# A change to a kernel

A Trainium2 kernel in raw Bass. Each change is traced through the code before it is run; then its result is given, and at the end why.

## The inputs

From the reference program:

~~~python
D_MODEL = 1024
BATCH = 1
SEQ = 2048
DEPTH = 1
PLE_DIM = 256
RWKV_HEADS = 8
RWKV_HEAD_DIM = 64
RWKV_WIDTH = RWKV_HEADS * RWKV_HEAD_DIM
DECAY_LORA = 64
AAA_LORA = 64
MV_LORA = 32
GATE_LORA = 128
LNX_EPS = 64e-5
SWA_Q_HEADS = 8
SWA_KV_HEADS = 2
SWA_HEAD_DIM = 64
SWA_GROUP = SWA_Q_HEADS // SWA_KV_HEADS
SWA_WIDTH = SWA_Q_HEADS * SWA_HEAD_DIM
SWA_KV_WIDTH = SWA_KV_HEADS * SWA_HEAD_DIM
WINDOW = 128
BLOCK = 128
ATTN_SCALE = 1.0 / math.sqrt(SWA_HEAD_DIM)
REL_BUCKETS = 32
REL_MAX_DIST = 128
MIX_WIDTH = RWKV_WIDTH + SWA_WIDTH
D_FF = 4 * D_MODEL
NORM_EPS = 1e-6
RWKV_COLS = 3 * RWKV_WIDTH + DECAY_LORA + AAA_LORA + GATE_LORA
SWA_COLS = SWA_WIDTH + 2 * SWA_KV_WIDTH
IN_COLS = RWKV_COLS + SWA_COLS
kernel_name = "hymba_rwkv7_swa_sink_hybrid"
_drawn_inputs = setup_inputs
def setup_inputs(seed: int = 0) -> dict:
    key = jax.random.key(seed)
    ks = iter(jax.random.split(key, 40))
    f32 = jnp.float32
    def nrm(shape, scale):
        return jax.random.normal(next(ks), shape, f32) * scale
    def gain(shape):
        return 1.0 + nrm(shape, 0.05)
    L, Lm1 = DEPTH, DEPTH - 1
    return {
        "x": nrm((BATCH, SEQ, D_MODEL), 1.0),
        "p": nrm((DEPTH, BATCH, SEQ, PLE_DIM), 1.0),
        "norm_mix_g": gain((L, D_MODEL)),
        "w_in": nrm((L, D_MODEL, IN_COLS), D_MODEL ** -0.5),
        "mu_shift": jax.random.uniform(next(ks), (L, RWKV_COLS), f32),
        "w0": jax.random.uniform(next(ks), (L, RWKV_WIDTH), f32, -5.0, 0.0),
        "w_up": nrm((L, DECAY_LORA, RWKV_WIDTH), 0.1),
        "a0": nrm((L, RWKV_WIDTH), 0.1),
        "a_up": nrm((L, AAA_LORA, RWKV_WIDTH), 0.5 * AAA_LORA ** -0.5),
        "g_up": nrm((L, GATE_LORA, RWKV_WIDTH), GATE_LORA ** -0.5),
        "vres_down": nrm((Lm1, D_MODEL, MV_LORA), D_MODEL ** -0.5),
        "mu_vres": jax.random.uniform(next(ks), (Lm1, MV_LORA), f32),
        "v0": 1.0 + nrm((Lm1, RWKV_WIDTH), 0.1),
        "vres_up": nrm((Lm1, MV_LORA, RWKV_WIDTH), 0.5 * MV_LORA ** -0.5),
        "k_k": 0.85 + nrm((L, RWKV_WIDTH), 0.05),
        "k_a": 1.0 + nrm((L, RWKV_WIDTH), 0.05),
        "r_k": nrm((L, RWKV_HEADS, RWKV_HEAD_DIM), 0.1),
        "lnx_g": gain((L, RWKV_WIDTH)),
        "lnx_b": nrm((L, RWKV_WIDTH), 0.01),
        "sinks": nrm((L, SWA_Q_HEADS), 1.0),
        "rel_bias": nrm((REL_BUCKETS, SWA_Q_HEADS), 0.5),
        "w_out": nrm((L, MIX_WIDTH, D_MODEL), MIX_WIDTH ** -0.5),
        "norm_mlp_g": gain((L, D_MODEL)),
        "w_ff_up": nrm((L, D_MODEL, D_FF), D_MODEL ** -0.5),
        "w_ff_down": nrm((L, D_FF, D_MODEL), D_FF ** -0.5),
        "ple_proj": nrm((L, PLE_DIM, D_MODEL), PLE_DIM ** -0.5),
        "ple_norm_g": gain((L, D_MODEL)),
        "ple_gate": nrm((L, D_MODEL, D_MODEL), D_MODEL ** -0.5),
        "final_norm_g": gain((D_MODEL,)),
    }
def setup_inputs(seed=0):
    import zlib
    import numpy as np
    out = dict(_drawn_inputs(seed))
    spreads = {}
    factors = {'w_up': 3.183,
     'a0': 3.799,
     'k_k': 14.715,
     'k_a': 2.73,
     'lnx_g': 3.455,
     'lnx_b': 30.276,
     'sinks': 8.0,
     'ple_norm_g': 3.36,
     'rel_bias': 3.228}
    for name, (base, spread) in spreads.items():
        noise = np.random.default_rng([zlib.crc32(name.encode()), seed]).standard_normal(out[name].shape)
        drawn = base * np.exp(spread * noise) if base else spread * noise
        out[name] = __import__('jax').numpy.asarray(drawn.astype(out[name].dtype))
    for name, factor in factors.items():
        out[name] = (out[name] * factor).astype(out[name].dtype)
    return out
~~~

## The kernel

This version passes the check below. Parts that the changes do not touch are left out, as marked.

~~~python
from contextlib import ExitStack
import numpy as np
import concourse.bass as bass
from concourse import mybir
F32 = mybir.dt.float32
F32R = mybir.dt.float32r
ALU = mybir.AluOpType
ACT = mybir.ActivationFunctionType
AX = mybir.AxisListType
P = 128
SEQ, D, PLE, FF = 2048, 1024, 256, 4096
DK = D // P
# ... lines 13 to 26 left out
TBK = 512
# ... lines 28 to 73 left out
            continue
        half = BUCKETS // 2
        if d < half:
            b = d
        else:
            b = half + int(np.float32(np.log(np.float32(d) / np.float32(half))) / np.float32(np.log(P / half))
                           * np.float32(BUCKETS - half))
        o[min(b, BUCKETS - 1), m] = 1
    return o
class Marks:
    def __init__(self, sem, steps):
        self.sem, self.steps, self.seen = sem, steps, 0
        self.place = {s: i for i, s in enumerate(steps)}
        assert len(self.place) == len(steps)
    def mark(self, step):
        assert self.steps[self.seen % len(self.steps)] == step, (self.steps[self.seen % len(self.steps)], step)
        self.seen += 1
        return self.sem
    def done(self, n, step):
        return self.sem, n * len(self.steps) + self.place[step] + 1
each = lambda s, a, b: [f"{s}{i}_{j}" for i in range(a) for j in range(b)]
upto = lambda s, n: [f"{s}{i}" for i in range(n)]
NORM_PE = upto("turn", 4)
NORM_DVE = [f"{s}{j}" for j in range(TPB) for s in ("inv", "xn")] + upto("lo", DK)
NORM_ACT = [f"{s}{j}" for j in range(TPB) for s in ("ss", "rms")] + upto("hi", DK)
FIRST_ACT = [f"{s}{j}" for j in range(2) for s in ("ss", "rms")] + upto("hi", DK) + [f"{s}{j}" for j in range(2, TPB) for s in ("ss", "rms")] + ["inv_row"]
FIRST_DVE = upto("lo", DK) + ["inv"] + upto("z", ZT)
PROJ_PE = upto("z", ZT)
PROJ_ACT = upto("copy", ZT)
PROJ_DVE = [f"{s}{f}" for f in range(RWT) for s in ("first", "diff", "zs", "keep")]
MIX_PE = (["lora", "gate", "norm", "beta", "alpha", "kappa"] + upto("score", 4) + ["bonus", "av", "att0", "mz0", "mz1", "att1",
           "mz2", "mz3", "mz4", "q", "b", "pv", "uw",
           "sa0", "grow0", "sa1", "grow1", "y", "out"])
MIX_ACT = ["tanh", "sig_g", "kk_sq", "sw", "av", "p_inc", "p_inv", "p_exc", "gate", "beta_t", "avt",
           "exp0", "esink0", "exp1", "esink1", "att", "y_rms"]
logits_of = lambda n: [f"{s}{n}" for s in ("logit", "max", "top", "neg", "gap")]
probs_of = lambda n: [f"{s}{n}" for s in ("den", "inv", "probs", "pt")]
level_of = lambda l: [f"{s}{l}" for s in ("z", "up", "m")]
MIX_DVE = (["kk_raw", "cum", "ascale", "kk_max", "kk_inv", "cumx", "kmod", "kka", "v_t", "alpha", "beta", "rk", "kappa", "ends", "rho", "alpha_t", "kappa_t"]
           + upto("mask", 4) + ["init", "up0", "m0", "yb", "corner"] + logits_of(0) + level_of(1) + ["v_turn"] + level_of(2) + probs_of(0) + level_of(3) + logits_of(1)
           + level_of(4) + [f"z{LEVELS}", "inv_t", "inv", "xt64", "q"] + probs_of(1)
           + ["b", "wT", "sa0", "grow0", "state0", "sa1", "y_sum", "y_mean", "y", "y_sq", "grow1", "state1", "y_var", "y_inv", "y_norm", "rw", "rw_yb", "rw_gate"])
MIX_STEPS = 26
def per_group(step, tail):
    out = []
    for g in range(HG):
        out += step(g, "up") + (tail if g == HG - 1 else []) + step(g, "down")
    return out
FIN_PE = (each("out", 2, 4) + upto("turn", DK)
          + per_group(lambda g, s: [f"up{g}_{i}" for i in range(8)] if s == "up" else [f"down{g}_{n}_{j}" for n in range(2) for j in range(4)],
                      [])
          + each("ple", 2, 4) + upto("xt", DK) + each("gate", 2, 4))
for _turned, _last in (("turn0", "out1_3"), ("xt0", "ple1_3")):
# ... lines 127 to 137 stand in the diff
FIN_DVE[FIN_DVE.index("h_lo1_0") + 1:FIN_DVE.index("h_lo1_0") + 1] = upto("p_turn", 2)
END_ACT = upto("sum0_", 4) + ["sum1_0", "rms0"] + [f"{s}{j - (s == 'left')}" for j in range(1, 4) for s in ("sum1_", "rms", "left")] + ["left3"]
END_DVE = upto("gained", 4) + ["rest"] + [f"{s}{j}" for j in range(4) for s in ("inv", "right")]
LAST_ACT = upto("fss", 4) + upto("frms", 4)
LAST_DVE = [f"{s}{j}" for j in range(4) for s in ("finv", "fout")]
FIN_CHUNKS = 8 + HG * 16 + 2 + 8
BESIDE_PROJ = (4, 6, 6, 9, 9, 11, 13, 14, 15, 17, 19, 21, 22, 24, 25, 26, 27, 28, 30, 31, 32, 34, 35, 35, 37, 39, 39, 40, 40, 41, 42,
               43, 44, 44, 45, 46, 47, 48, 49, 51, 52, 53, 54, 55, 56, 57, 58, 59, 61, 61, 63, 65, 65, 66, 66, 68, 68, 72, 72, 74,
               75, 77, 78, 79, 80, 81, 82, 83, 84, 84, 85, 85, 86, 87, 88, 88, 90, 91, 91, 92, 92, 93, 95, 97, 97, 98, 99, 101, 103,
               104, 105, 107, 108, 109, 110, 110, 111, 111, 112, 113, 115, 117, 118, 119)
BESIDE_FIN = (0, 2, 2, 3, 3, 6, 6, 8, 11, 13, 19, 23, 25, 27, 29, 30, 32, 33, 34, 35, 36, 37, 39, 39, 41, 41, 42, 42, 42, 46, 46,
              47, 47, 48, 49, 50, 52, 53, 55, 57, 59, 60, 62, 63, 64, 65, 66, 67, 69, 70, 71, 71, 72, 73, 73, 73, 78, 78, 78, 79,
              80, 82, 84, 85, 87, 89, 91, 93, 95, 96, 97, 98, 100, 101, 104, 104, 105, 105, 106, 106, 106, 110, 110, 111, 112,
              112, 113, 115, 116, 119, 121, 123, 127, 129, 132, 132, 133, 136, 137, 142, 145, 147, 148, 153)
def side_by_side(fill, tiles, places):
    assert len(places) == MIX_STEPS * len(tiles)
    given = 0
    for i, place in enumerate(places):
        while given < place:
            next(fill)
            given += 1
        next(tiles[i // MIX_STEPS])
    for t in tiles:
        assert next(t, None) is None
    for _ in fill:
        pass
def one_after_another(*parts):
    for p in parts:
        yield from p
def whole_program(norm, proj, mix, fin):
    for part in (norm(0), proj(0)):
        for _ in part:
            pass
    side_by_side(one_after_another(proj(1), proj(2), proj(3)), [mix(t) for t in range(TPB)], BESIDE_PROJ)
    for b in range(1, BLOCKS):
        side_by_side(fin(b - 1), [mix(t) for t in range(b * TPB, (b + 1) * TPB)], BESIDE_FIN)
    for _ in fin(BLOCKS - 1):
        pass
STAGES = {}
def norm_and_project(nc, x, w_in, params, consts, zT, onehot, rel_bias, skew):
    STAGES["project"] = (w_in, onehot, rel_bias)
def mix_tokens(nc, zT, mixT, params, consts, hrows, sinks, w_up, a_up, g_up, lnx_g, lnx_b, skew, w_out, first_block):
    STAGES["mix"] = (zT, hrows, sinks, w_up, a_up, g_up, lnx_g, lnx_b, skew)
def finish_layer(nc, x, p, mixT, out, params, consts, ple_g, final_g, w_out, w_up, w_down, w_ple, w_gate, first_block):
    w_in, onehot, rel_bias = STAGES["project"]
    zT, hrows, sinks, w_lora, a_lora, g_lora, lnx_g, lnx_b, skew = STAGES["mix"]
    raw_f, stage_f, raw_in_pair, first_in = first_block
    with ExitStack() as ctx:
        sb = lambda n, s, d=F32: ctx.enter_context(nc.sbuf_tensor(n, s, d))
        sem = lambda n: ctx.enter_context(nc.semaphore(n))
        ps = ctx.enter_context(nc.psum_tensor("ps", [P, 8, 512], F32))
        par, con = sb("par", [P, NPV]), sb("con", [P, NCC])
        raw = raw_f[:, :, :, :].rearrange("p s k f -> p (s k f)").rearrange("p (r c) -> p r c", r=4)
        w_hi, w_lo = sb("w_hi", [P, 2, 1024], F32R), sb("w_lo", [P, 2, 1024], F32R)
        act_hi, act_lo = sb("act_hi", [P, DK, TBK], F32R), sb("act_lo", [P, DK, TBK], F32R)
        h_hi, h_lo = sb("h_hi", [P, DK, TBK], F32R), sb("h_lo", [P, DK, TBK], F32R)
        e, xr = stage_f, sb("x", [P, TPB, D])
        tmp = sb("tmp", [P, 2, 512])
# ... lines 196 to 244 left out
        hT = ((h_hi, h_lo), (act_hi, act_lo))
        norm_bank = lambda b, k: 2 + k % 2 if b else k
        turn_bank = lambda k: (0, 1, 2, 3, 0, 1, 2, 0)[k]
        up_bank = lambda g, i: (i + 3) % 4 if g == 0 else i % 4
        last_up = lambda g, bank: 4 + (bank + 1) % 4 if g == 0 else 4 + bank
# ... lines 250 to 266 left out
        fin_pe, fin_act, fin_dve = Marks(sem("fin_pe"), FIN_PE), Marks(sem("fin_act"), FIN_ACT), Marks(sem("fin_dve"), FIN_DVE)
        end_act, end_dve = Marks(sem("end_act"), END_ACT), Marks(sem("end_dve"), END_DVE)
        last_act, last_dve = Marks(sem("last_act"), LAST_ACT), Marks(sem("last_dve"), LAST_DVE)
        h_act, h_dve = Marks(sem("h_act"), upto("hi", 4)), Marks(sem("h_dve"), upto("lo", 4))
# ... lines 271 to 297 left out
        with nc.Block() as block:
            @block.sync
            def _(sp):
# ... lines 301 to 342 left out
                def load_h(b):
                    sp.wait_ge(rw_stored, 16 * TPB * (b + 1))
                    sp.wait_ge(att_stored, 16 * TPB * (b + 1))
                    sp.wait_ge(*(fin_pe.done(b - 1, f"down{HG - 1}_1_3") if b else proj_pe.done(2, f"z{ZT - 1}")))
                    sp.dma_start(h_lo[:, :, :].bitcast(F32), mixT[:, :, b * TBK:(b + 1) * TBK].rearrange("k p t -> p k t")).then_inc(h_in, 16)
# ... lines 348 to 354 left out
                def proj(b):
                    for f in range(ZT):
# ... lines 357 to 361 left out
                        sp.dma_start(zT[f, :, PADC + b * TBK:PADC + (b + 1) * TBK], tmp[:, f % 2, :]).then_inc(z_stored[f % 2], 16)
# ... lines 363 to 453 left out
            def _(pe):
# ... lines 455 to 700 left out
                def fin(b):
# ... lines 702 to 707 left out
                    def by_tokens(s, hi, lo, k0, j, first, final, name, opens):
# ... lines 709 to 716 left out
                        if final:
                            mm.then_inc(fin_pe.mark(name), 1)
                    def turn(name, low, k):
# ... lines 720 to 722 left out
                            mm = T.transpose(ps[:, turn_bank(k), j * P:(j + 1) * P], xr[:, j, k * P:(k + 1) * P], ident)
                        mm.then_inc(fin_pe.mark(f"{name}{k}"), 1)
                    for n in range(2):
                        for c in range(4):
                            s = chunk()
                            if n == 0:
                                pe.wait_ge(*h_dve.done(b, f"lo{c}"))
                            for j in range(4):
                                if c == 0:
                                    if n:
                                        done(fin_dve, f"out_add0_{j}")
                                    elif b:
                                        pe.wait_ge(*fin_act.done(b - 1, f"sig1_{j}"))
                                    else:
                                        pe.wait_ge(*(z_copied(BLOCKS - 1, ZT - 2 + j) if j < 2 else normed(BLOCKS - 1, f"lo{DK - 1}")))
                                if n == 1 and c == 3 and j == 3:
                                    done(fin_dve, "out_add1_0")
                                    turn("turn", "lo", 0)
                                by_tokens(s, h_hi, h_lo, 2 * c, j, c == 0, c == 3, f"out{n}_{j}", j == 0)
                                if j % 2:
                                    yield
                    def up_half(s, g, i, half):
                        bank = up_bank(g, i)
                        for k in range(4 * half, 4 * half + 4):
                            if g == 0 and i == 0:
                                done(fin_dve, f"lo{k if half else 3}")
                            wh, wl = (w[:, s, k * P:(k + 1) * P] for w in (w_hi, w_lo))
                            mm = T.matmul(ps[:, bank, :], wh, act_hi[:, k, :], start=(k == 0), stop=False)
                            if k == 0:
                                mm.then_inc(w_used, 1)
                            T.matmul(ps[:, bank, :], wh, act_lo[:, k, :], start=False, stop=False)
                            mm = T.matmul(ps[:, bank, :], wl, act_hi[:, k, :], start=False, stop=(k == DK - 1))
                        if half:
                            mm.then_inc(fin_pe.mark(f"up{g}_{i}"), 1)
                    for r in range(4):
                        if r < 2:
                            for k in (2 * r, 2 * r + 1) if r else (1,):
                                done(fin_dve, f"out_add1_{k}")
                                turn("turn", "lo", k)
                        elif r == 2:
                            turn("turn", "lo", 4)
                            turn("turn", "lo", 5)
                        else:
                            turn("turn", "lo", 6)
                            first_chunk = chunk()
                            up_half(first_chunk, 0, 0, 0)
                            turn("turn", "lo", 7)
                        yield
                    for g in range(HG):
                        for i in range(8):
                            s = chunk() if g or i else first_chunk
                            if g == 0 and 1 <= i < 4:
                                done(fin_dve, ("lo7", "lo5", "lo6")[i - 1])
# ... lines 776 to 782 stand in the diff
                            up_half(s, g, i, 1)
                            yield
                        for n in range(2):
                            for c in range(4):
                                s = chunk()
                                if n == 0:
                                    done(fin_dve, f"h_lo{g}_{2 * c + 1}")
                                for j in range(4):
                                    if c == 0:
# ... lines 792 to 798 stand in the diff
                    for n in range(2):
                        s = chunk()
                        if n == 0:
                            done(fin_dve, "p_lo1")
                        for j in range(4):
                            done(*((fin_act, f"e_copy0_{j}") if n else (fin_dve, f"down_add{HG - 1}_1_{j}")))
                            if n and j == 3:
                                done(fin_act, "e_copy1_0")
                                turn("xt", "x2_lo", 0)
                            by_tokens(s, act_hi, act_lo, 6, j, True, True, f"ple{n}_{j}", j == 0)
                            if j % 2:
                                yield
                    for r in range(4):
                        if r < 2:
                            for k in (2 * r, 2 * r + 1) if r else (1,):
                                done(fin_act, f"e_copy1_{k}")
                                turn("xt", "x2_lo", k)
                        elif r == 2:
                            turn("xt", "x2_lo", 4)
                            turn("xt", "x2_lo", 5)
                        else:
                            turn("xt", "x2_lo", 6)
                            first_chunk = chunk()
                            done(fin_dve, "x2_lo3")
                            by_tokens(first_chunk, act_hi, act_lo, 0, 3, True, False, "", True)
                            turn("xt", "x2_lo", 7)
                        yield
                    for n in range(2):
                        for c in range(4):
                            s = chunk() if n or c else first_chunk
                            for at_j, j in enumerate(range(4) if n or c else (1, 2, 0)):
                                if c == 0:
                                    done(*((fin_act, f"sig0_{j}") if n else (fin_dve, f"x2_lo{(7, 5, 6)[j]}")))
                                by_tokens(s, act_hi, act_lo, 2 * c, j, c == 0, c == 3, f"gate{n}_{j}", j == 0 and (n or c))
                                if at_j % 2:
                                    yield
                            if n == 0 and c == 0:
                                yield
                whole_program(norm, proj, mix, fin)
            @block.scalar
            def _(act):
                S = nc.scalar
                def high(n, freed=None):
                    if n > LAST_CHUNK:
                        return
                    act.wait_ge(raw_in[n % 4], landed[n])
                    if freed:
                        act.wait_ge(*freed)
                    elif n >= 2:
                        act.wait_ge(w_used, n)
                    S.activation(w_hi[:, n % 2, :], raw[:, n % 4, :], ACT.Copy).then_inc(w_hi_done, 1)
                def norm_sums(b, j):
                    marks, n = (norm_act, b - 1) if b else (first_act, 0)
# ... lines 852 to 856 left out
                    S.activation(e[:, j, :], xr[:, j, :], ACT.Square, accum_out=stat[:, 0, j:j + 1]).then_inc(marks.mark(f"ss{j}"), 1)
                    act.wait_ge(*marks.done(n, f"ss{j}"))
                    S.activation(stat[:, 0, j:j + 1], stat[:, 0, j:j + 1], ACT.Sqrt, scale=1.0 / D, bias=eps[:, 0:1]).then_inc(
                        marks.mark(f"rms{j}"), 1)
                def norm_high(b, r):
                    act.wait_ge(*norm_pe.done(b, f"turn{r}"))
                    for k in (2 * r, 2 * r + 1):
                        S.activation(hT[b % 2][0][:, k, :], ps[:, norm_bank(b, k), :], ACT.Copy, scale=gain_of[0][:, k:k + 1]).then_inc(
                            (norm_act if b else first_act).mark(f"hi{k}"), 1)
                def split_mix(b, c):
                    if c == 0:
                        act.wait_ge(h_in, 16 * (b + 1))
                    S.activation(h_hi[:, 2 * c:2 * c + 2, :], h_lo[:, 2 * c:2 * c + 2, :].bitcast(F32), ACT.Copy).then_inc(h_act.mark(f"hi{c}"), 1)
# ... lines 870 to 878 left out
                def bias_rows(f):
                    if f == 1:
                        act.wait_ge(ext_ps, 1)
                        S.activation(ext, ps[0:HEADS, M0, 0:EXT], ACT.Copy).then_inc(ext_sb, 1)
# ... lines 883 to 892 left out
                def copy_z(b, f):
# ... lines 894 to 897 left out
                    else:
                        act.wait_ge(z_stored[f % 2], 16 * (b * (ZT // 2) + f // 2))
                        dst = tmp[:, f % 2, :]
                    S.activation(dst, ps[:, f % 2, :], ACT.Copy).then_inc(proj_act.mark(f"copy{f}"), 1)
                def proj(b):
                    for f in range(ZT):
                        high(proj_chunk(b, f) + 1)
                        yield
                        if b == 0 and f == 0:
# ... lines 907 to 909 left out
                            S.activation(row0, ps[:, 2, :], ACT.Copy).then_inc(first_act.mark("inv_row"), 1)
# ... lines 911 to 926 left out
                def mix(t):
# ... lines 928 to 931 left out
                    def exps(r):
                        after(mix_dve, f"gap{r}")
                        for i in range(4):
                            o = S.activation(logit[:, i, :], logit[:, i, :], ACT.Exp, bias=neg[:, i:i + 1], accum_out=den[:, i:i + 1])
                        o.then_inc(mix_act.mark(f"exp{r}"), 1)
                        S.activation(esink[:, :], gap[:, :], ACT.Exp).then_inc(mix_act.mark(f"esink{r}"), 1)
                    def copy(step, dst, src, made):
                        after(mix_pe, made)
                        S.activation(dst, src, ACT.Copy).then_inc(mix_act.mark(step), 1)
                    for step in range(MIX_STEPS):
                        if step == 0:
                            act.wait_ge(rw_in, 16 * (t + 1))
                            S.activation(zs[0:HD, 12, :], zs[0:HD, 12, :], ACT.Tanh).then_inc(mix_act.mark("tanh"), 1)
                            S.activation(zs[:, 13, :], zs[:, 13, :], ACT.Sigmoid).then_inc(mix_act.mark("sig_g"), 1)
                            after(mix_dve, "kk_raw")
                            S.activation(work[:, T1, :], work[:, KK, :], ACT.Square).then_inc(mix_act.mark("kk_sq"), 1)
                        if step == 1:
                            after(mix_pe, "lora")
                            for name, dst, bank, base in (("sw", SW, M3, "w0"), ("av", AV, M0, "a0")):
                                for f in range(PAIRS):
                                    o = S.activation(four(dst)[:, f, :], ps[:, bank, f * P:(f + 1) * P], ACT.Sigmoid, bias=col(base)[:, f:f + 1])
                                o.then_inc(mix_act.mark(name), 1)
                        if step == 3:
                            after(mix_dve, "cum")
                            S.activation(pp[:, 1, :, :], four(CUM), ACT.Exp, scale=-DECAY).then_inc(mix_act.mark("p_inc"), 1)
                            S.activation(four(PINV), four(CUM), ACT.Exp, scale=DECAY).then_inc(mix_act.mark("p_inv"), 1)
# ... lines 958 to 960 left out
                            S.activation(pp[:, 0, :, :], four(SW), ACT.Exp, scale=-DECAY).then_inc(mix_act.mark("p_exc"), 1)
# ... lines 962 to 966 left out
                        if step == 8:
                            after(mix_pe, "av")
                            of_head = avt.rearrange("p (f a v) -> p a f v", a=2, v=HD)
                            S.activation(of_head[:, 0], ps[:, M0, 0:PAIRS * HD].rearrange("p (f v) -> p f v", f=PAIRS), ACT.Copy)
                            for c in range(2):
                                o = S.activation(of_head[tok64(c), 1], ps[held64(c, 1), M3, 0:PAIRS * HD].rearrange("p (f v) -> p f v", f=PAIRS), ACT.Copy)
                            o.then_inc(mix_act.mark("avt"), 1)
                        if step in (9, 12):
                            exps(step // 12)
                        if step == 16:
                            copy("att", attT.rearrange("p j (i t) -> p i j t", i=P // SUB),
                                 ps[:, M0:M0 + P // SUB, 0:P].rearrange("p i (j t) -> p i j t", j=PAIRS), "pv")
                        if step == 22:
                            after(mix_dve, "y_var")
                            S.activation(yvar[:, :], yvar[:, :], ACT.Sqrt, scale=1.0 / HD, bias=lnx_eps[:, 0:1]).then_inc(mix_act.mark("y_rms"), 1)
                        yield
                def fin(b):
                    done = lambda marks, step: act.wait_ge(*marks.done(b, step))
                    at = 0
                    def chunk(freed=None):
                        nonlocal at
                        high(fin_chunk(b, at) + 1, freed)
                        at += 1
                    def sums(n, j):
                        done(fin_dve, f"out_add{n}_{j}")
                        if n or j:
                            done(fin_act, f"ss{(4 * n + j - 1) // 4}_{(j - 1) % 4}")
                        S.activation(tmp[:, 0, :], xr[:, j, n * 512:(n + 1) * 512], ACT.Square, accum_out=stat[:, 4 + n, j:j + 1]).then_inc(
                            fin_act.mark(f"ss{n}_{j}"), 1)
                    for i in range(8):
                        chunk()
                        yield
                        if b and i in (1, 2):
                            last_sums(b - 1, i - 1)
                        if i in (4, 5):
                            if b == 0:
                                for s in range(2):
                                    act.wait_ge(z_stored[s], 16 * (ZT // 2) * BLOCKS)
                            for j in (2 * i - 8, 2 * i - 7):
                                sums(0, j)
                        if i == 7:
                            for j in range(3):
                                sums(1, j)
                        yield
                    for r in range(4):
                        if r == 2:
                            sums(1, 3)
                        if r == 3:
                            chunk(fin_pe.done(b, "out1_3"))
                        for k in (2 * r, 2 * r + 1):
                            done(fin_pe, f"turn{k}")
                            S.activation(act_hi[:, k, :], ps[:, turn_bank(k), :], ACT.Copy, scale=gain_of[1][:, k:k + 1]).then_inc(fin_act.mark(f"hi{k}"), 1)
                        yield
                    done(fin_dve, "ss")
                    S.activation(stat[:, 5, :], stat[:, 4, :], ACT.Sqrt, scale=1.0 / D, bias=eps[:, 0:1]).then_inc(fin_act.mark("rms"), 1)
                    for g in range(HG):
                        for i in range(8):
                            if g or i:
                                chunk()
# ... lines 1026 to 1036 stand in the diff
                        if g == HG - 1:
                            done(fin_dve, "p_turn1")
                            done(fin_pe, f"up{g}_7")
                            for k in range(2):
                                S.activation(act_hi[:, 6 + k, :], pT[:, k, :], ACT.Copy).then_inc(fin_act.mark(f"p_hi{k}"), 1)
                        for i in range(8):
                            chunk()
                            yield
                            yield
                    def x2_high(k):
                        done(fin_pe, f"xt{k}")
                        S.activation(act_hi[:, k, :], ps[:, turn_bank(k), :], ACT.Copy).then_inc(fin_act.mark(f"x2_hi{k}"), 1)
                    for n in range(2):
                        chunk()
                        yield
                        for j in range(4):
                            if n and j == 3:
                                x2_high(0)
                            done(fin_pe, f"ple{n}_{j}")
                            S.activation(e[:, j, n * 512:(n + 1) * 512], ps[:, j, :], ACT.Copy).then_inc(fin_act.mark(f"e_copy{n}_{j}"), 1)
                        yield
                    for r in range(4):
                        if r == 3:
                            chunk(fin_pe.done(b, "ple1_3"))
                        for k in (2 * r, 2 * r + 1) if r else (1,):
                            x2_high(k)
                        yield
                    for i in range(8):
                        if i:
                            chunk()
                        yield
                        if i == 0:
                            for j in range(4):
                                done(fin_act, f"ess{j - 1}" if j else "e_copy1_3")
                                S.activation(junk, e[:, j, :], ACT.Square, accum_out=stat[:, 2, j:j + 1]).then_inc(fin_act.mark(f"ess{j}"), 1)
                            for j in range(4):
                                done(fin_act, f"ess{j}")
                                S.activation(stat[:, 2, j:j + 1], stat[:, 2, j:j + 1], ACT.Sqrt, scale=1.0 / D, bias=eps[:, 0:1]).then_inc(
                                    fin_act.mark(f"erms{j}"), 1)
                        if b < BLOCKS - 1 and i in (4, 5):
                            split_mix(b + 1, 2 * (i - 4))
                            split_mix(b + 1, 2 * (i - 4) + 1)
                        if b == BLOCKS - 1 and i == 5:
                            for j in range(TPB):
                                end_sum(j, 0)
                        if i % 4 == 3:
                            n = i // 4
                            for j in range(4):
                                done(fin_pe, f"gate{n}_{j}")
                                if n or j >= 2:
                                    done(fin_dve, f"gmul{n if j >= 2 else n - 1}_{(j + 2) % 4}")
                                S.activation(tmp[:, j % 2, :], ps[:, j, :], ACT.Sigmoid).then_inc(fin_act.mark(f"sig{n}_{j}"), 1)
                        yield
                junk = tmp[:, :, :].rearrange("p a t -> p (a t)")
                def end_sum(j, n):
                    act.wait_ge(*fin_dve.done(BLOCKS - 1, f"x_add{n}_{j}"))
                    S.activation(work[:, 4 * n + j, :] if 4 * n + j < 7 else kappa_t[:, :], e[:, j, n * 512:(n + 1) * 512], ACT.Square,
                                 accum_out=stat[:, 3 + n, j:j + 1]).then_inc(end_act.mark(f"sum{n}_{j}"), 1)
                def end_left(j):
                    act.wait_ge(*end_dve.done(0, f"inv{j}"))
                    act.wait_ge(*end_dve.done(0, f"gained{j}"))
                    S.activation(e[:, j, 0:512], xr[:, j, 0:512], ACT.Copy, scale=stat[:, 3, j:j + 1]).then_inc(end_act.mark(f"left{j}"), 1)
                def last_sum(b, j, to):
                    act.wait_ge(*fin_dve.done(b, f"x_add1_{j}"))
                    S.activation(to, e[:, j, :], ACT.Square, accum_out=stat[:, 3, j:j + 1]).then_inc(last_act.mark(f"fss{j}"), 1)
                def last_rms(b, j):
                    act.wait_ge(*last_act.done(b, f"fss{j}"))
                    S.activation(stat[:, 3, j:j + 1], stat[:, 3, j:j + 1], ACT.Sqrt, scale=1.0 / D, bias=eps[:, 0:1]).then_inc(
# ... lines 1105 to 1124 left out
                S.activation(stat[:, 3, 0:1], eps[:, :], ACT.Sqrt)
                whole_program(norm, proj, mix, fin)
                for j in range(TPB):
# ... lines 1128 to 1130 left out
                    S.activation(stat[:, 3, j:j + 1], stat[:, 4, j:j + 1], ACT.Sqrt, scale=1.0 / D, bias=stat[:, 5, j:j + 1]).then_inc(
# ... lines 1132 to 1146 left out
            def _(dve):
# ... lines 1148 to 1164 left out
                def split_mix(b, c):
                    dve.wait_ge(*h_act.done(b, f"hi{c}"))
                    part = slice(2 * c, 2 * c + 2)
                    V.tensor_tensor(h_lo[:, part, :], h_lo[:, part, :].bitcast(F32), h_hi[:, part, :].bitcast(F32),
# ... lines 1169 to 1176 left out
                def proj(b):
                    for f in range(ZT):
# ... lines 1179 to 1186 left out
                        if b == 0:
# ... lines 1188 to 1192 left out
                            else:
                                dve.wait_ge(z_stored[f % 2], 16 * (f // 2))
                                dst = tmp[:, f % 2, :]
                            V.tensor_tensor(dst, ps[:, f % 2, :], row0, ALU.mult).then_inc(first_dve.mark(f"z{f}"), 1)
                        if f < RWT:
# ... lines 1198 to 1209 left out
                            V.tensor_tensor(tmp[:, f % 2, :], before, now, ALU.subtract).then_inc(proj_dve.mark(f"diff{f}"), 1)
                            dve.wait_ge(*proj_dve.done(b, f"diff{f}"))
                            V.scalar_tensor_tensor(tmp[:, f % 2, :], tmp[:, f % 2, :], col("mu")[:, f:f + 1], now, ALU.mult, ALU.add).then_inc(
# ... lines 1213 to 1221 left out
                def mix(t):
# ... lines 1223 to 1278 left out
                    for step in range(MIX_STEPS):
# ... lines 1280 to 1344 left out
                        if 8 <= step < 8 + LEVELS:
# ... lines 1346 to 1351 left out
                            V.tensor_tensor(xx[:, 0, :, :], xx[:, 1, :, :],
                                            cst("level_mask")[:, l * SUB:(l + 1) * SUB].unsqueeze(1).broadcast_to([P, HEADS, SUB]),
                                            ALU.mult).then_inc(mix_dve.mark(f"up{l}"), 1)
                            own(f"up{l}")
# ... lines 1356 to 1438 left out
                        if step == 23:
                            after(mix_act, "y_rms")
                            V.reciprocal(yvar[:, :], yvar[:, :]).then_inc(mix_dve.mark("y_inv"), 1)
                            own("y_inv")
                            V.tensor_tensor(y3, y3, over(yvar[:, :], HD), ALU.mult).then_inc(mix_dve.mark("y_norm"), 1)
                        if step == 24:
                            after(mix_pe, "out")
                            dve.wait_ge(rw_stored, 16 * t) if t else None
                            for f in range(PAIRS):
                                o = V.tensor_scalar(rw[:, f, :], ps[:, M0, f * P:(f + 1) * P], ln[:, 0, f:f + 1], ln[:, 1, f:f + 1], ALU.mult, ALU.add)
                            o.then_inc(mix_dve.mark("rw"), 1)
                            own("rw")
                            V.tensor_tensor(rw[:, :, :], rw[:, :, :], yb[:, :, :], ALU.add).then_inc(mix_dve.mark("rw_yb"), 1)
                            own("rw_yb")
                            after(mix_act, "gate")
                            V.tensor_tensor(rw[:, :, :], rw[:, :, :], gate[:, :, :], ALU.mult).then_inc(mix_dve.mark("rw_gate"), 1)
                        yield
                def fin(b):
                    done = lambda marks, step: dve.wait_ge(*marks.done(b, step))
                    half = lambda n: slice(n * 512, (n + 1) * 512)
                    at = 0
                    def chunk():
                        nonlocal at
                        low(fin_chunk(b, at) + 1)
                        at += 1
                    for n in range(2):
                        for c in range(4):
                            chunk()
                            yield
                            if c == 3:
                                if n == 0:
                                    dve.wait_ge(x_in, 16 * (b + 1))
                                for j in range(4):
                                    done(fin_pe, f"out{n}_{j}")
                                    V.tensor_tensor(xr[:, j, half(n)], ps[:, j, :], xr[:, j, half(n)], ALU.add).then_inc(fin_dve.mark(f"out_add{n}_{j}"), 1)
                            if b and n and c == 0:
                                for j in range(TPB):
                                    last_scale(b - 1, j)
                            yield
                    for r in range(4):
                        if r == 2:
                            done(fin_act, "ss1_3")
                            V.tensor_tensor(stat[:, 4, :], stat[:, 4, :], stat[:, 5, :], ALU.add).then_inc(fin_dve.mark("ss"), 1)
                        for k in (2 * r, 2 * r + 1):
                            done(fin_act, f"hi{k}")
                            V.scalar_tensor_tensor(act_lo[:, k, :], ps[:, turn_bank(k), :], gain_of[1][:, k:k + 1], act_hi[:, k, :].bitcast(F32),
                                                   ALU.mult, ALU.subtract).then_inc(fin_dve.mark(f"lo{k}"), 1)
                        yield
                    done(fin_act, "rms")
                    V.reciprocal(stat[:, 1, :], stat[:, 5, :]).then_inc(fin_dve.mark("inv"), 1)
                    done(fin_dve, "inv")
                    V.tensor_tensor(stat[:, 4, :], stat[:, 1, :], stat[:, 1, :], ALU.mult).then_inc(fin_dve.mark("inv_sq"), 1)
                    for g in range(HG):
# ... lines 1492 to 1497 stand in the diff
                            if g == 1 and i == 0:
                                dve.wait_ge(p_in, 16 * (P // SUB) * (b + 1))
                                for k in range(2):
                                    V.transpose(pT[:, k, :], pin[:, k, :, :].rearrange("p t d -> p (t d)")).then_inc(fin_dve.mark(f"p_turn{k}"), 1)
                            yield
                        if g == HG - 1:
                            for k in range(2):
                                done(fin_act, f"p_hi{k}")
                                V.tensor_tensor(act_lo[:, 6 + k, :], pT[:, k, :], act_hi[:, 6 + k, :].bitcast(F32), ALU.subtract).then_inc(
                                    fin_dve.mark(f"p_lo{k}"), 1)
                        for n in range(2):
                            for c in range(4):
                                chunk()
                                yield
                                if c == 3:
                                    for j in range(4):
                                        done(fin_pe, f"down{g}_{n}_{j}")
                                        V.scalar_tensor_tensor(xr[:, j, half(n)], ps[:, j, :], stat[:, 4, j:j + 1], xr[:, j, half(n)],
                                                               ALU.mult, ALU.add).then_inc(fin_dve.mark(f"down_add{g}_{n}_{j}"), 1)
                                yield
                    for n in range(2):
                        chunk()
                        yield
                        yield
                    for r in range(4):
                        for k in (2 * r, 2 * r + 1):
                            done(fin_act, f"x2_hi{k}")
                            V.tensor_tensor(act_lo[:, k, :], ps[:, turn_bank(k), :], act_hi[:, k, :].bitcast(F32), ALU.subtract).then_inc(
                                fin_dve.mark(f"x2_lo{k}"), 1)
                        yield
                    for i in range(8):
                        chunk()
                        yield
                        if i == 1:
                            dve.wait_ge(gain_in, 16 * (2 * b + 1))
                            for j in range(4):
                                done(fin_act, f"erms{j}")
                                V.reciprocal(stat[:, 2, j:j + 1], stat[:, 2, j:j + 1]).then_inc(fin_dve.mark(f"einv{j}"), 1)
                                done(fin_dve, f"einv{j}")
                                V.scalar_tensor_tensor(e[:, j, :], e[:, j, :], stat[:, 2, j:j + 1], gain, ALU.mult, ALU.mult).then_inc(
                                    fin_dve.mark(f"e_norm{j}"), 1)
                        if b < BLOCKS - 1 and i in (4, 5):
                            split_mix(b + 1, 2 * (i - 4))
                            split_mix(b + 1, 2 * (i - 4) + 1)
                        if b == BLOCKS - 1 and i == 5:
                            dve.wait_ge(gain_in, 16 * (2 * b + 2))
                            for j in range(4):
                                done(fin_dve, f"x_add0_{j}")
                                V.tensor_tensor(xr[:, j, 0:512], e[:, j, 0:512], gain[:, 0:512], ALU.mult).then_inc(end_dve.mark(f"gained{j}"), 1)
                        if b == BLOCKS - 1 and i == 6:
                            dve.wait_ge(*end_act.done(0, "sum0_3"))
                            V.tensor_scalar(stat[:, 5, :], stat[:, 3, :], 1.0 / D, NORM_EPS, ALU.mult, ALU.add).then_inc(end_dve.mark("rest"), 1)
                        if i % 4 == 3:
                            n = i // 4
                            for j in range(4):
                                done(fin_act, f"sig{n}_{j}")
                                done(fin_dve, f"e_norm{j}")
                                V.tensor_tensor(e[:, j, half(n)], tmp[:, j % 2, :], e[:, j, half(n)], ALU.mult).then_inc(fin_dve.mark(f"gmul{n}_{j}"), 1)
# ... lines 1556 to 1579 left out
def pack(inputs):
# ... lines 1581 to 1586 left out
    up = f("w_ff_up")[0]
    down = f("w_ff_down")[0]
    a = {
# ... lines 1590 to 1599 left out
        "w_ff_up": chunks(up, 2 * HG, 2, 4),
# ... lines 1601 to 1629 left out
~~~

## The check

Each version is built for the chip and then run in the instruction-level simulator with its race detector on. The run must end, and the outputs must be finite and agree with the reference within bounds. A version can fail by a data race, a semaphore race, a deadlock, NaN or inf, wrong values, a read of memory that it has not written, or a refusal by the build. The simulator fills memory that was never written with NaN and refuses most reads of bytes that still belong to an earlier tile. The race detector takes semaphore waits and drains, with what follows from them, as order. Queue order serves between TensorE's matmuls and transposes, except in the row-tile case below; on another engine it does not order a compute instruction's write after an earlier compute instruction's read, whatever the distance. It also counts as data races, when nothing orders them, two engines on one PSUM bank and 32-partition quadrant, reads included; two matmuls from different row tiles of one tiling mode into one bank and quadrant; and two Pool instructions in which different Q7 cores both read or both write the same 16 partitions, the cores being counted from each operand's start partition. A wait on an engine's compute instruction covers its earlier compute instructions. Most reads of SBUF or PSUM bytes last written under another tensor's name are refused, padding included.

## Change 1, to the kernel above

~~~diff
--- before.py
+++ after.py
@@ -127,11 +127,11 @@
     FIN_PE.remove(_turned)
     FIN_PE.insert(FIN_PE.index(_last), _turned)
 FIN_ACT = (upto("ss0_", 4) + upto("ss1_", 3) + upto("hi", 4) + ["ss1_3"] + [f"hi{k}" for k in range(4, DK)] + ["rms"]
-           + per_group(lambda g, s: [f"{s}{g}_{i}" for i in range(8) for s in ("relu", "square", "exact")] if s == "up" else [], upto("p_hi", 2))
+           + per_group(lambda g, s: [f"{s}{g}_{i}" for i in range(8) for s in ("square", "exact")] if s == "up" else [], upto("p_hi", 2))
            + each("e_copy", 2, 4)[:-1] + ["x2_hi0", "e_copy1_3"] + [f"x2_hi{k}" for k in range(1, DK)] + [f"{s}{j}" for s in ("ess", "erms") for j in range(4)]
            + each("sig", 2, 4))
 FIN_DVE = (each("out_add", 2, 4) + upto("lo", 4) + ["ss"] + [f"lo{k}" for k in range(4, DK)] + ["inv", "inv_sq"]
-           + per_group(lambda g, s: [f"h_lo{g}_{i}" for i in range(8)] if s == "up"
+           + per_group(lambda g, s: [f"{s}{g}_{i}" for i in range(8) for s in ("relu", "h_lo")] if s == "up"
                        else [f"down_add{g}_{n}_{j}" for n in range(2) for j in range(4)], upto("p_lo", 2))
            + upto("x2_lo", DK) + [f"{s}{j}" for j in range(4) for s in ("einv", "e_norm")]
            + [f"{s}{n}_{j}" for n in range(2) for j in range(4) for s in ("gmul", "x_add")])
@@ -776,7 +776,7 @@
                             elif g and i < 4:
                                 done(fin_dve, f"down_add{g - 1}_1_{i}")
                             elif i >= 4:
-                                done(fin_act, f"relu{g}_{i - 4}")
+                                done(fin_dve, f"relu{g}_{i - 4}")
                             if g or i:
                                 up_half(s, g, i, 0)
                             yield
@@ -792,7 +792,7 @@
                                         if n:
                                             done(fin_dve, f"down_add{g}_0_{j}")
                                         else:
-                                            done(fin_act, f"relu{g}_{last_up(g, j)}")
+                                            done(fin_dve, f"relu{g}_{last_up(g, j)}")
                                     by_tokens(s, h_hi, h_lo, 2 * c, j, c == 0, c == 3, f"down{g}_{n}_{j}", j == 0)
                                     if j % 2:
                                         yield
@@ -1026,11 +1026,7 @@
                             yield
                             if g == 0 and i == 0 and b:
                                 act.wait_ge(out_stored, 16 * TPB * b)
-                            done(fin_pe, f"up{g}_{i}")
-                            if g or i >= 2:
-                                done(fin_dve, f"h_lo{g if i >= 2 else g - 1}_{(i - 2) % 8}")
-                            S.activation(tmp[:, i % 2, :], ps[:, up_bank(g, i), :], ACT.Relu).then_inc(fin_act.mark(f"relu{g}_{i}"), 1)
-                            done(fin_act, f"relu{g}_{i}")
+                            done(fin_dve, f"relu{g}_{i}")
                             S.activation(h_hi[:, i, :], tmp[:, i % 2, :], ACT.Square).then_inc(fin_act.mark(f"square{g}_{i}"), 1)
                             S.activation(tmp[:, i % 2, :], tmp[:, i % 2, :], ACT.Square).then_inc(fin_act.mark(f"exact{g}_{i}"), 1)
                             yield
@@ -1492,6 +1488,8 @@
                         for i in range(8):
                             chunk()
                             yield
+                            done(fin_pe, f"up{g}_{i}")
+                            V.tensor_scalar(tmp[:, i % 2, :], ps[:, up_bank(g, i), :], 0.0, None, ALU.max).then_inc(fin_dve.mark(f"relu{g}_{i}"), 1)
                             done(fin_act, f"exact{g}_{i}")
                             V.tensor_tensor(h_lo[:, i, :], tmp[:, i % 2, :], h_hi[:, i, :].bitcast(F32), ALU.subtract).then_inc(
                                 fin_dve.mark(f"h_lo{g}_{i}"), 1)
~~~

### Trace

1. The diff, in order.
 - `FIN_ACT` loses the `relu` marks and keeps `square`, `exact`.
 - `FIN_DVE` gains `relu{g}_{i}` before each `h_lo{g}_{i}`.
 - PE `fin`, up phase: the wait for a free bank at i >= 4 moves to `fin_dve`.
 - PE `fin`, down phase: the wait for bank j at n = 0 moves to `fin_dve`.
 - ACT `fin`: the waits on `up`, on the older `h_lo` and on its own `relu` go, with the Relu itself. A wait on `fin_dve` relu replaces them.
 - DVE `fin`: a wait on `up{g}_{i}` and a `tensor_scalar` max from `ps[:, up_bank(g, i), :]` into `tmp[:, i % 2, :]`.

2. Do the mark lists match the issue order? For g = 0, DVE marks relu0_0, h_lo0_0, relu0_1 and so on, as the list does. In the new comprehension the inner `s` has its own scope, so `if s == "up"` still tests the lambda's argument. For g = 1 the line `FIN_DVE.index("h_lo1_0") + 1` inserts `p_turn0`, `p_turn1` after h_lo1_0 and before relu1_1. The code issues the transposes after h_lo1_0 in trip i = 0, so `mark` asserts nothing. In the last group `p_lo` follows h_lo7, as the tail does. ACT marks square, exact per trip, which matches its list. Every printed `done` on a relu now names `fin_dve`.

3. Is the new operand legal? `V.tensor_scalar(tmp, ps, 0.0, None, ALU.max)` has one fp32 PSUM input of 512 elements (one bank), an immediate and an fp32 SBUF output. The Trainium skill's PSUM page lets VectorE read PSUM, and there is only one PSUM tensor input. The second scalar is None with no second operation. The printed calls always give both, so the default is not visible here; one operation is an ordinary form. The value is max(x, 0), equal to Relu, and `tmp` stays fp32.

4. Is `tmp` safe between trips? The removed wait was `done(fin_dve, f"h_lo{...}_{(i - 2) % 8}")`. DVE relu_i writes slot i % 2, which DVE h_lo_(i-2) read, and queue order does not cover a write after a read on this engine. Trip i = 2 by hand: DVE issues relu0, waits exact0, issues h_lo0, relu1, waits exact1, issues h_lo1, relu2. Slot 0 is read by h_lo0. ACT's square1 waits `fin_dve` for relu1, whose count lies above h_lo0's, so h_lo0 is finished before square1 and exact1. DVE waits exact1 before relu2. The chain h_lo0, relu1, square1, exact1, relu2 closes it. Trip i = 7 does the same through exact6 for h_lo5.

5. Across groups: relu1_0 writes slot 0, last read by h_lo0_6. DVE waited exact0_7, behind ACT's wait for relu0_7, which covers h_lo0_6. relu1_1 writes slot 1, read by h_lo0_7; DVE waits exact1_0, behind relu1_0, which covers h_lo0_7. Both close.

6. Who used `tmp` before relu0_0 and relu0_1? ACT `sums` write slot 0 up to ss1_3. DVE passes `done(fin_act, "rms")` before the groups, and that covers all earlier ACT work, including the sigmoids of block b-1 and the last_sums issued in fin(b). DVE's own gmul reads of block b-1 precede out_add of block b, for which ACT waits in `sums` before rms. For b = 0 the zT stores read both slots; ACT waits `z_stored` for both before its sums, and rms follows. DVE inherits that order. The bodies of last_scale and last_sums are left out; four stores per block (`16 * TPB * b`) do not fit the two half-row slots of `tmp`, so the `out_stored` wait, still on ACT, fits a guard for `e`.

7. Does the removed ACT wait on `up{g}_{i}` leave h_hi open? Square writes `h_hi[:, i, :]`, read by the matmuls of down g-1 (or of out for g = 0). ACT waits relu{g}_i, DVE waited up{g}_i first, and PE marks that after those matmuls. The order passes through DVE. h_lo{g-1}_i also read h_hi[i] on DVE and is covered by the relu count. The p_hi writes keep their own `done(fin_pe, f"up{g}_7")`.

8. Read after write: square reads `tmp` after relu on another engine, with the count closing it. h_lo reads `tmp` after exact_i, which is above relu_i. Exact overwriting `tmp` after square on ACT is an unaltered pair.

9. PSUM banks. For g = 0, i = 4 the bank is 3, as for i = 0, and PE waits relu0_0. In the down phase bank 2 at g = 0 gives last_up = 4 + 3 = 7, and up_bank(0, 7) = 10 % 4 = 2, correct. Bank 0 gives 5, with up_bank(0, 5) = 0. At g = 1 bank j gives 4 + j, also right. Between `up` and relu no other engine touches the bank: PE reaches it after lo7, lo5, lo6 or down_add, all DVE reads that follow the ACT reads. The mix banks are reached through M names that are not printed, and the new read touches banks 0 to 3, as the old one did.

10. Is there a cycle? PE ends up_i in its segment 2i + 1. DVE waits for it in segment 2i + 1, after `low` for the next chunk in segment 2i. ACT puts `high` for the next chunk in segment 2i (for g = 0, i = 0 already before the groups, at r == 3) and waits relu_i in 2i + 1, before any mix step placed there. DVE then waits exact_i, which needs relu_i and, for g = 0, i = 0 with b > 0, ACT's `out_stored` wait. PE's up_4 asks for relu_0 from segment 1; the down phase, from segment 16, asks for relu_7 from segment 15. Every wait points back or to a same-segment producer that does not wait in return.

11. Semaphores: ACT's wait on `fin_dve` is met only by ordered DVE increments, and `place` is recomputed for all waiters, in later blocks too through `n * len(self.steps)`. No space is added.

12. Weighing: the riskiest access is DVE's relu_i write to `tmp[:, i % 2, :]` after h_lo_(i-2) read it. It is closed by `done(fin_act, f"exact{g}_{i}")` of the trip before, with ACT's `done(fin_dve, f"relu{g}_{i}")`. What remains is the None operand default and the unprinted lines. The forecast is a pass.

Verdict before the run: it passes the check (chance of passing: 90 in 100).

### Result

The version passed the check. It also gave the right result on a Trainium2 chip.

## Why change 1 passed

A near version was refused by the build:

~~~text
AssertionError: scalar_tensor_tensor: in0 and in1 cannot both be in PSUM; an instruction reads at most one non-scalar input from PSUM (copy one to SBUF first)
  line 1571, in _: whole_program(norm, proj, mix, fin)
  line 173, in whole_program: side_by_side(fin(b - 1), [mix(t) for t in range(b * TPB, (b + 1) * TPB)], BESIDE_FIN)
  line 157, in side_by_side: next(fill)
  line 1491, in fin: V.scalar_tensor_tensor(tmp[:, i % 2, :], ps[:, up_bank(g, i), :], 0.0, ps[:, up_bank(g, i), :], ALU.max, ALU.mult).then_inc(
~~~

From that version to this one:

~~~diff
--- before.py
+++ after.py
@@ -128,5 +128,5 @@
     FIN_PE.insert(FIN_PE.index(_last), _turned)
 FIN_ACT = (upto("ss0_", 4) + upto("ss1_", 3) + upto("hi", 4) + ["ss1_3"] + [f"hi{k}" for k in range(4, DK)] + ["rms"]
-           + per_group(lambda g, s: [f"square{g}_{i}" for i in range(8)] if s == "up" else [], upto("p_hi", 2))
+           + per_group(lambda g, s: [f"{s}{g}_{i}" for i in range(8) for s in ("square", "exact")] if s == "up" else [], upto("p_hi", 2))
            + each("e_copy", 2, 4)[:-1] + ["x2_hi0", "e_copy1_3"] + [f"x2_hi{k}" for k in range(1, DK)] + [f"{s}{j}" for s in ("ess", "erms") for j in range(4)]
            + each("sig", 2, 4))
@@ -1028,5 +1028,6 @@
                                 act.wait_ge(out_stored, 16 * TPB * b)
                             done(fin_dve, f"relu{g}_{i}")
-                            S.activation(h_hi[:, i, :], tmp[:, i % 2, :], ACT.Copy).then_inc(fin_act.mark(f"square{g}_{i}"), 1)
+                            S.activation(h_hi[:, i, :], tmp[:, i % 2, :], ACT.Square).then_inc(fin_act.mark(f"square{g}_{i}"), 1)
+                            S.activation(tmp[:, i % 2, :], tmp[:, i % 2, :], ACT.Square).then_inc(fin_act.mark(f"exact{g}_{i}"), 1)
                             yield
                         if g == HG - 1:
@@ -1489,7 +1490,6 @@
                             yield
                             done(fin_pe, f"up{g}_{i}")
-                            V.scalar_tensor_tensor(tmp[:, i % 2, :], ps[:, up_bank(g, i), :], 0.0, ps[:, up_bank(g, i), :], ALU.max, ALU.mult).then_inc(
-                                fin_dve.mark(f"relu{g}_{i}"), 1)
-                            done(fin_act, f"square{g}_{i}")
+                            V.tensor_scalar(tmp[:, i % 2, :], ps[:, up_bank(g, i), :], 0.0, None, ALU.max).then_inc(fin_dve.mark(f"relu{g}_{i}"), 1)
+                            done(fin_act, f"exact{g}_{i}")
                             V.tensor_tensor(h_lo[:, i, :], tmp[:, i % 2, :], h_hi[:, i, :].bitcast(F32), ALU.subtract).then_inc(
                                 fin_dve.mark(f"h_lo{g}_{i}"), 1)
~~~

The change moves the Relu to VectorE, which must now read a PSUM bank. `V.tensor_scalar(tmp[:, i % 2, :], ps[:, up_bank(g, i), :], 0.0, None, ALU.max)` names that bank once. ScalarE then squares the SBUF result twice: into `h_hi`, and in place in `tmp`.

The near version squared inside the VectorE instruction: `V.scalar_tensor_tensor` took `ps[:, up_bank(g, i), :]` as both `in0` and `in1`. The build refused it because both "cannot both be in PSUM". Naming the same bytes twice does not help. The Trainium skill's PSUM page has the same limit of one PSUM tensor input, and says that a second one is read as zeros without an error. The near version was not run past the build, so the rest of it is untested.

With the operand legal, reuse of `tmp` is the next risk. The removed wait on `h_lo` two trips back is replaced by a chain. ScalarE's `done(fin_dve, f"relu{g}_{i}")` covers the earlier `h_lo`, and VectorE passes `done(fin_act, f"exact{g}_{i}")` before the next trip's relu. For slot 0 this runs `h_lo` 0, `relu` 1, `exact` 1, `relu` 2. The order of the VectorE queue alone would not serve, by the check's rule on a write after a read.

The trace in hindsight. The forecast was right. Step 3 decided the operand question, with "only one PSUM tensor input", and steps 4 and 5 closed the reuse of `tmp`. Step 9 is false where it says that PE reaches the bank after "lo7, lo5, lo6 or down_add": for g = 0, i = 0 the bank is 3, guarded by `lo3`, and from i = 4 on the guard is the relu count. The build and the passing run settle the doubt about `None` as second scalar. Step 6 guessed from left-out lines what `out_stored` guards; the pass shows no conflict there but does not show which buffer it protects. Step 9 also left the mix banks to unprinted names, and the pass showed no collision.

To carry over. When elementwise work on a matmul result moves to VectorE, count the non-scalar PSUM inputs of the new instruction, the same bank named twice counting as two. Then follow the waits for each reused SBUF slot, since the engine's own queue order does not protect a write after a read.
